# A change to a kernel

A Trainium2 kernel in raw Bass. Each change is traced through the code before it is run; then its result is given, and at the end why.

## The inputs

From the reference program:

~~~python
D_MODEL = 1024
BATCH = 1
SEQ = 512
DEPTH = 1
DEC_BATCH = 8
DEC_SEQ = 1
PAST_LEN = 2048
PAGE_SIZE = 128
HEAD_DIM = 64
GDN_HEADS = 8
FOX_HEADS = 8
GDN_WIDTH = GDN_HEADS * HEAD_DIM
FOX_WIDTH = FOX_HEADS * HEAD_DIM
MIX_WIDTH = GDN_WIDTH + FOX_WIDTH
CONV_WIDTH = 4
GDN_CHUNK = 64
FOX_BLOCK = 128
PROJ_SPLITS = (GDN_WIDTH, GDN_WIDTH, GDN_WIDTH, GDN_WIDTH, GDN_HEADS, GDN_HEADS, FOX_WIDTH, FOX_WIDTH, FOX_WIDTH, FOX_HEADS)
PROJ_WIDTH = 4 * GDN_WIDTH + 2 * GDN_HEADS + 3 * FOX_WIDTH + FOX_HEADS
PEER_HEADS = 8
N_KEYS = 128
N_EXPERTS = N_KEYS * N_KEYS
PEER_TOPK = 16
PEER_DK_HALF = 128
PEER_BLOCK = 256
N_MOD = 6
EPS = 1e-6
kernel_name = 'hymba_gdn_fox_peer_adaln_step'
~~~

The reference program's inputs, by name, type and shape:

~~~text
x_prompt: float32 [1, 512, 1024]
x_sample: float32 [8, 1, 1024]
cache_k: float32 [1, 160, 128, 8, 64]
cache_v: float32 [1, 160, 128, 8, 64]
cache_logf: float32 [1, 160, 128, 8]
state_conv: float32 [1, 8, 3, 1536]
state_delta: float32 [1, 8, 8, 64, 64]
page_table: int32 [8, 16]
c_prompt: float32 [1, 1024]
c_sample: float32 [8, 1024]
w_mod: float32 [1, 1024, 6144]
b_mod: float32 [1, 6144]
w_in: float32 [1, 1024, 3608]
conv_w: float32 [1, 4, 1536]
a_log: float32 [1, 8]
dt_bias: float32 [1, 8]
gdn_norm_w: float32 [1, 64]
fox_fb: float32 [1, 8]
w_out: float32 [1, 1024, 1024]
peer_wq: float32 [1, 1024, 2048]
peer_subkeys: float32 [1, 8, 2, 128, 128]
peer_u: float32 [1, 16384, 1024]
peer_v: float32 [1, 16384, 1024]
final_norm_w: float32 [1024]
~~~

## The kernel

This version passes the check below. Parts that the changes do not touch are left out, as marked.

~~~python
from contextlib import ExitStack
from dataclasses import dataclass
import concourse.bass as bass
from concourse import mybir
F32 = mybir.dt.float32
U32 = mybir.dt.uint32
I32 = mybir.dt.int32
ALU = mybir.AluOpType
ACT = mybir.ActivationFunctionType
AXX = mybir.AxisListType.X
P = 128
D_MODEL, SEQ, NB = 1024, 512, 8
HEADS, HD = 8, 64
WID = HEADS * HD
PAGES = 16
KT = D_MODEL // P
TILES = SEQ // P
TOK = SEQ + NB
CONV = 3 * WID
TAPS = 4
NEXP, NKEY, TOPK, PH = 16384, 128, 16, 8
# ... lines 22 to 27 left out
LATE = 1
# ... lines 29 to 44 left out
def hybrid_decoder_step(nc, a, o):
    ctx = ExitStack()
    with ctx:
        sems = {}
        def S(name):
            if name not in sems:
                sems[name] = ctx.enter_context(nc.semaphore(name))
            return sems[name]
        def sb(name, shape, dt=F32):
            return ctx.enter_context(nc.sbuf_tensor(name, shape, dt))
        def dram(name, shape):
            return nc.dram_tensor(name, shape, F32, kind="Internal").ap()
        ident = sb("ident", [P, P])
# ... lines 58 to 65 left out
        HT = sb("HT", [P, KT, TOK])
        MV = sb("MV", [P, 4, D_MODEL])
        RQ64 = sb("RQ64", [P, 328])
        R1 = sb("R1", [P, 14336])
        R2 = sb("R2", [P, 14700])
        banks = [ctx.enter_context(nc.psum_tensor(f"bank{i}", [P, 512], F32)) for i in range(8)]
        def part(_t, _at, _n, /, **dims):
            v = _t[:, _at:_at + _n]
            if not dims:
                return v
            names = list(dims)
            return v.rearrange(f"row ({' '.join(names)}) -> row {' '.join(names)}", **{k: dims[k] for k in names[1:]})
        GT = part(R1, 0, 6144, t=TILES, c=CONV)
        GZ = [part(R1, 6144 + (t + 3) % TILES * WID, WID) for t in range(TILES)]
# ... lines 80 to 136 left out
        PVA = part(small, 896, 32, b=NB, j=4)
        W = [part(R2, n * 4096, 4096, k=KT, n=512) for n in range(2)]
# ... lines 139 to 145 stand in the diff
        X1 = part(R1, 8320, 2048, n=2, d=D_MODEL)
        LB = [[part(R2, b * 3584 + i * 512, 512, m=4, c=P) for i in range(7)] for b in range(2)]
# ... lines 148 to 155 left out
        def gates_of(i):
            return GZ[i] if i < LATE else LATE_GATES
        H2 = [part(R2, 10240, 1024), MV[:, 3, :]]
        HS2 = part(R2, 12652, 1024)
# ... lines 160 to 168 stand in the diff
        V16 = part(R1, 10880, 32, p=2, n=16)
        I16 = R1[:, 10912:10944].bitcast(U32).rearrange("q (p n) -> q p n", p=2)
        IF = part(R1, 10944, 32, p=2, n=16)
# ... lines 172 to 197 left out
        def h2_rows(t):
            return H2[t % 2] if t < TILES else HS2[0:NB, :]
        def x1_rows(t):
            return X1[:, t % 2, :] if t < TILES else XS1[0:NB, :]
# ... lines 202 to 217 left out
        SS = small[:, 540:560]
# ... lines 219 to 239 left out
        CWN = small[0:48, 896:1024]
# ... lines 241 to 253 left out
        mod_d = dram("mod_d", [9, 6 * D_MODEL])
        scs_d = dram("scs_d", [NB, 2048])
        pick_d = dram("pick_d", [2, NB * PH, TOPK])
        gt_d = dram("gt_d", [TILES, P, CONV])
        gz_d = dram("gz_d", [TILES, P, WID])
        pools = {"A": [0, 1, 2], "V": [3], "D": [4, 5, 6, 7]}
        taken = {"A": 0, "V": 0, "D": 0}
        job_of = {}
        newest = [None]
        last_job = []
        def take_bank(job, pool):
            n = taken[pool]
            taken[pool] += 1
            size = len(pools[pool])
            b = pools[pool][n % size]
            if n >= size:
                nc.tensor.wait_ge(S(f"bank{b}_free"), n // size)
            job_of[job] = (b, n // size + 1)
            newest[0] = job
            return banks[b]
        def full_bank(eng, job):
            b, use = job_of[job]
            eng.wait_ge(S(f"bank{b}_full"), use)
            return banks[b]
        def job_done(eng, job):
            b, use = job_of[job]
            eng.wait_ge(S(f"bank{b}_full"), use)
        def job_read(eng, job):
            b, use = job_of[job]
            eng.wait_ge(S(f"bank{b}_free"), use)
        def full(job):
            return S(f"bank{job_of[job][0]}_full")
        def free(job):
            return S(f"bank{job_of[job][0]}_free")
# ... lines 288 to 298 left out
        before = [next((m for m in range(n - 1, -1, -1) if slot_of[m] == slot_of[n]), None) for n in range(len(chunks))]
# ... lines 300 to 322 left out
            w_parts += [(tile, "wo", c) for c in range(2)] + [(tile, "wq", c) for c in range(4)]
# ... lines 324 to 337 left out
        STEPS = 16
        UNITS = TILES * PH
# ... lines 340 to 364 left out
        def nth_norm(name):
            return 5 + NORMS.index(name)
        def nth_h2(t):
            return 5 + t
        SAMPLES = UNITS
        units = list(range(28)) + [SAMPLES] + list(range(28, UNITS))
        steps_ = [(n, s_) for n in units for s_ in range(NB if n == SAMPLES else STEPS)]
        at_step = {step_: g for g, step_ in enumerate(steps_)}
        AHEAD, BEHIND = 3, 2
        events = range(len(steps_) + BEHIND)
        def step_at(e):
            return steps_[e] if 0 <= e < len(steps_) else (None, None)
# ... lines 377 to 385 left out
        def _(pe):
            def mm(out, lhsT, rhs, start=True, stop=True, sem=None, **k):
                i = nc.tensor.matmul(out, lhsT, rhs, start=start, stop=stop, **k)
                if sem is not None:
                    i.then_inc(sem, 1)
                return i
            def tr(out, in_, sem=None):
                n = in_.shape[0]
                i = nc.tensor.transpose(out, in_, ident[0:n, 0:n])
                if sem is not None:
                    i.then_inc(sem, 1)
# ... lines 397 to 403 left out
            pe.wait_ge(S("silu_c"), 1)
            b = take_bank("cT", "A")
# ... lines 406 to 412 stand in the diff
                b = take_bank(("mod", j), "D")
                for k in range(KT):
# ... lines 415 to 419 left out
            def mod_spread(j):
                pe.wait_ge(S("mod_row"), 4 * j + 4)
                b = take_bank(("mp", j), "A")
                for g in range(4):
                    mm(b[:, g * P:(g + 1) * P], ident[:, 32 * g:32 * g + 1].to_broadcast([P, P]), MR(j), sem=full(("mp", j)) if g == 3 else None)
                b = take_bank(("ms", j), "A")
                for g in range(4):
                    mm(b[0:NB, g * P:(g + 1) * P], ident[:, 32 * g + 1:32 * g + 9], MR(j), sem=full(("ms", j)) if g == 3 else None)
# ... lines 428 to 433 left out
            def first_turn(t):
                n = P if t < 4 else NB
                pe.wait_ge(S("h_ready"), t + 1)
# ... lines 437 to 631 left out
            def decay(i, hb):
                b = take_bank(("dec", i, hb), "D")
                for m, h in enumerate(range(hb, HEADS, 2)):
                    mm(b[:, m * P:(m + 1) * P], G[:, i, h:h + 1].to_broadcast([P, P]), upper[:, :],
                       sem=full(("dec", i, hb)) if m == 3 else None)
# ... lines 637 to 699 left out
            def state_step(i):
                b = take_bank(("dS", i), "D")
                for j in range(4):
                    mm(b[:, j * P:(j + 1) * P], delta(i).kG[:, j * P:(j + 1) * P], delta(i).VN[:, 2 * j:2 * j + 2, :].rearrange("p h d -> p (h d)"),
                       sem=full(("dS", i)) if j == 3 else None)
            def out_turn(i, half):
# ... lines 706 to 710 left out
                job = ("oT", i, half)
# ... lines 712 to 715 left out
            def mix_part(t, c, w, ks, last=None):
                n = P if t < 4 else NB
                job = ("wo", c, t)
# ... lines 719 to 754 left out
            def second_turn(t, half):
# ... lines 756 to 760 left out
                job = ("h2T", t, half)
# ... lines 762 to 764 left out
            def query_part(i, c, j, w, ks):
                n = P if i < TILES - 1 else P + NB
                job = ("qT", i, c, j)
# ... lines 768 to 772 left out
            def scores(i, c):
# ... lines 774 to 776 left out
                for j in range(4):
                    mm(b[:, j * P:(j + 1) * P], QT[:, c * 4 + j, 0:P], KEYT[:, c * 4 + j, :], sem=full(("score", i, c)) if j == 3 else None)
                if i == TILES - 1:
                    b = take_bank(("score", 4, c), "D")
                    for j in range(4):
                        mm(b[0:NB, j * P:(j + 1) * P], QT[:, c * 4 + j, P:P + NB], KEYT[:, c * 4 + j, :], sem=full(("score", 4, c)) if j == 3 else None)
# ... lines 783 to 798 left out
            def head_scores(h):
# ... lines 800 to 802 left out
                for x in range(2):
                    mm(b[:, x * P:(x + 1) * P], QT[:, 2 * h + x, 0:P], KEYT[:, 2 * h + x, :], sem=full(("score", 0, 0, h)) if x else None)
# ... lines 805 to 817 left out
            w = w_slot(pe, 0, "wq", 1)
            for j in range(4):
# ... lines 820 to 827 stand in the diff
                        if j == 4:
                            pe.wait_ge(S("sample_attention"), 1)
                    w = w_slot(pe, i, "wo", c) if q == 0 else W[w_parts.index((i, "wo", c)) % 2]
# ... lines 831 to 862 left out
            def sample_row(t, half):
                b = take_bank(("row", t, half), "D")
                mm(b[:, :], ident[0:NB, t:t + 1].to_broadcast([NB, P]), HS2[0:NB, half * 512:half * 512 + 512], sem=full(("row", t, half)))
# ... lines 866 to 868 left out
            def value_step(g, n, s_):
                t, h = divmod(n, PH)
                k = n * STEPS + s_
# ... lines 872 to 878 stand in the diff
                mm(hi[:, :], DG[:, k % 4, :], UV[g % UN][:, 1536:2048], first, last, S("v_used"))
            def value_pair(g, n, s_):
                t, h = divmod(n, PH)
                k = n * STEPS + s_
# ... lines 883 to 889 stand in the diff
                for bank, at in ((lo, 1024), (hi, 1536)):
                    for b in range(2):
                        mm(bank[64 * b:64 * b + 64, :], DGH[:, (k + b) % 4, :], UV[(g + b) % UN][:, at:at + 512], first, last,
                           S("v_used") if bank is hi else None)
            def sample_step(g, t):
                pe.wait_ge(S("weights"), g + 1)
                if t == 0:
                    take_bank(("ys", 0), "D")
                    take_bank(("ys", 1), "D")
                pe.wait_ge(S(f"uv_in{g % UN}"), 16 * (g // UN + 1))
                for half in range(2):
                    mm(banks[job_of["ys", half][0]][0:NB, :], AM[:, t * 8:t * 8 + 8], UV[g % UN][:, 1024 + half * 512:1536 + half * 512], t == 0, t == NB - 1,
                       S("v_used") if half else None)
            for e in events:
                g = e - BEHIND
                n, s_ = step_at(g)
                if n == SAMPLES:
                    sample_step(g, s_)
                elif n is not None and n >= PAIRED * PH:
# ... lines 909 to 914 stand in the diff
                    sample_row(t, half)
                if step_at(e) == (26, 2):
                    pe.wait_ge(S("picks_in"), 32)
                    b = take_bank("ixT", "D")
                    tr(b[:, 0:8], EISF[0:NB, :])
                    tr(b[:, 8:16], GTS[0:NB, :], full("ixT"))
# ... lines 921 to 927 stand in the diff
            act.wait_ge(S("cT_ready"), 1)
            nc.scalar.sem_inc(free("cT"), 1)
            b = full_bank(act, "cwT")
            A(small[:, 72:120], b[:, 0:48], ACT.Copy).then_inc(free("cwT"), 1)
            def first_root(t):
                n = P if t < 4 else NB
                act.wait_ge(S("sumsq"), t + 1)
                A(SS[0:n, 5 + t:6 + t], SS[0:n, t:t + 1], ACT.Sqrt, scale=1.0 / D_MODEL, bias=EPSB[0:n, :]).then_inc(S("root"), 1)
            def first_turned(t):
                n = P if t < 4 else NB
                for half in range(2):
                    b = full_bank(act, ("hT", t, half))
                    A(HT[:, half * 4:half * 4 + 4, t * P:t * P + n], b[:, 0:4 * n].rearrange("p (k n) -> p k n", k=4),
                      ACT.Copy).then_inc(S("hT_ready"), 1)
                    act.wait_ge(S("hT_ready"), 2 * t + half + 1)
                    act.sem_inc(free(("hT", t, half)), 1)
            first_root(0)
            for j in range(4):
                b = full_bank(act, ("mp", j))
                A(MV[:, j // 2, j % 2 * 512:j % 2 * 512 + 512], b[:, :], ACT.Copy).then_inc(S("mv_in"), 1)
                act.wait_ge(S("mv_in"), 2 * j + 1)
                act.sem_inc(free(("mp", j)), 1)
                b = full_bank(act, ("ms", j))
                A(MV[0:NB, 2 + j // 2, j % 2 * 512:j % 2 * 512 + 512], b[0:NB, :], ACT.Copy).then_inc(S("mv_in"), 1)
                act.wait_ge(S("mv_in"), 2 * j + 2)
                act.sem_inc(free(("ms", j)), 1)
            def sample_rows(job, col, func, scale=1.0):
                b = full_bank(act, job)
                for g in range(4):
                    A(PS[0:NB, col + g * P:col + (g + 1) * P], b[32 * g:32 * g + NB, 0:P], func, scale=scale).then_inc(S("sample_cols"), 1)
                    cols_done[0] += 1
                act.wait_ge(S("sample_cols"), cols_done[0])
                act.sem_inc(free(job), 1)
            cols_done = [0]
            for t in range(5):
                first_turned(t)
                if t < 4:
                    first_root(t + 1)
                    b = full_bank(act, ("fv", t))
                    A(VT[:, t, :], b[:, :], ACT.Copy).then_inc(free(("fv", t)), 1)
            sample_rows(("fq", 4), COL_FQ, ACT.Copy, HD ** -0.5)
            sample_rows(("fv", 4), COL_FV, ACT.Copy)
            for name, dst, scale, col in (("fq", FQ, HD ** -0.5, COL_FQ), ("fk", FK, 1.0, COL_FK)):
                if name == "fk":
                    sample_rows((name, 4), col, ACT.Copy, scale)
                for j in range(4):
                    b = full_bank(act, (name, j))
                    A(dst[:, j, :], b[:, :], ACT.Copy, scale=scale).then_inc(S(name + "_ready"), 1)
                    act.wait_ge(S(name + "_ready"), j + 1)
                    act.sem_inc(free((name, j)), 1)
            for t in range(4):
                b = full_bank(act, ("gz", t))
                A(GZ[t], b[:, :], ACT.Silu).then_inc(free(("gz", t)), 1)
# ... lines 981 to 1070 left out
            def solve_out(i, hb, lv):
# ... lines 1072 to 1074 left out
                A(delta(i).BATCH[hb][0], b[:, :].rearrange("p (m c) -> p m c", m=4), ACT.Copy,
                  scale=1.0 if i < LATE else -1.0).then_inc(free(("T", i, hb, lv)), 1)
            def corrected(i, hb, lv, name):
                b = full_bank(act, (name, i, hb, lv))
                A(delta(i).BATCH[hb][3 if name == "X" else 4], b[:, :].rearrange("p (m c) -> p m c", m=4),
                  ACT.Copy).then_inc(free((name, i, hb, lv)), 1)
            def keys_out(i):
                b = full_bank(act, ("wt", i))
                A(delta(i).WT, b[:, :].rearrange("p (j c) -> p j c", j=4), ACT.Copy).then_inc(free(("wt", i)), 1)
            def values_out(i):
                b = full_bank(act, ("vn", i))
                A(delta(i).VN, b[:, :].rearrange("p (h d) -> p h d", h=8), ACT.Copy).then_inc(free(("vn", i)), 1)
# ... lines 1087 to 1104 left out
            def root(name, t):
                n = P if t < 4 else NB
                act.wait_ge(S("sumsq"), nth_norm(name) + 1)
                A(SS[0:n, 5 + t:6 + t], SS[0:n, t:t + 1], ACT.Sqrt, scale=1.0 / D_MODEL, bias=EPSB[0:n, :]).then_inc(S("root"), 1)
            def second_turned(t, half):
# ... lines 1110 to 1112 left out
                A(HT[:, half * 4:half * 4 + 4, t * P:t * P + n], b[:, 0:4 * n].rearrange("p (k n) -> p k n", k=4),
                  ACT.Copy).then_inc(free(("h2T", t, half)), 1)
            def halves(t):
                low, high = h2_rows(t)[0:64], h2_rows(t)[64:P]
                act.wait_ge(S("h_ready"), nth_h2(t) + 1)
                job_done(act, ("h2T", t, 1))
                if t:
                    act.wait_ge(S("dots"), at_step[t * PH - 1, STEPS - 1] + 1)
                A(H2HIGH[64:P], high, ACT.Copy).then_inc(S("half_rows"), 1)
                A(H2HIGH[0:64], high, ACT.Copy).then_inc(S("half_rows"), 1)
                act.wait_ge(S("half_rows"), 3 * t + 2)
                A(high, low, ACT.Copy).then_inc(S("half_rows"), 1)
            def query_out(i, c, j):
                b = full_bank(act, ("qT", i, c, j))
                if i and j == 0:
                    act.wait_ge(S("picked"), (i - 1) * PH + 2 * c + 2)
                n = P if i < TILES - 1 else P + NB
                A(QT[:, c * 4 + j, 0:n], b[:, 0:n], ACT.Copy).then_inc(free(("qT", i, c, j)), 1)
            def scores_out(i, c):
                b = full_bank(act, ("score", i, c))
# ... lines 1133 to 1142 stand in the diff
                b = full_bank(act, ("key", q))
                A(KEYT[:, q * 4:q * 4 + 4, :], b[:, :].rearrange("p (b n) -> p b n", b=4), ACT.Copy).then_inc(free(("key", q)), 1)
# ... lines 1145 to 1149 left out
            def diagonal(g):
# ... lines 1151 to 1155 left out
                if k >= 4:
                    act.wait_ge(S("v_used"), at_step[divmod(k - 4, STEPS)] + 1)
                dst, ones_ = (DGH, FOLD) if n < PAIRED * PH else (DG, ident[:, :])
                A(dst[:, k % 4, :], ones_, ACT.Copy, scale=AG[:, n % 4, s_:s_ + 1]).then_inc(S("diagonal"), 1)
            def gelu(q):
# ... lines 1161 to 1169 left out
                for x in range(s_, s_ + 2):
                    if n == SAMPLES:
                        A(AM[:, 9 * x:9 * x + 1], DOTS[:, x:x + 1], ACT.Copy, scale=GTT[:, x:x + 1]).then_inc(S("weights"), 1)
                    else:
                        gate = (GATS if n < PAIRED * PH else GAT)[:, n % 4, x:x + 1]
                        A(AG[:, n % 4, x:x + 1], AG[:, n % 4, x:x + 1], ACT.Copy, scale=gate).then_inc(S("weights"), 1)
                diagonal(2 * q)
                diagonal(2 * q + 1)
            def head_scores_out(h):
                b = full_bank(act, ("score", 0, 0, h))
                A(QT[:, 2 * h:2 * h + 2, 0:P], b[:, 0:256].rearrange("p (b n) -> p b n", b=2), ACT.Copy).then_inc(free(("score", 0, 0, h)), 1)
# ... lines 1181 to 1190 left out
            def sample_mix(c):
                b = full_bank(act, ("wo", c, 4))
                for g in range(4):
                    at = c * 512 + g * P
                    A(HS2[0:NB, at:at + P], b[32 * g:32 * g + NB, 0:P], ACT.Copy).then_inc(S("sample_mix"), 1)
                act.wait_ge(S("sample_mix"), 4 * c + 4)
                act.sem_inc(free(("wo", c, 4)), 1)
# ... lines 1198 to 1225 left out
                elif kind == "oT":
                    out_turned(i, 0)
# ... lines 1228 to 1237 stand in the diff
                    gates(n + 1)
                if n is not None and n % PH == 2 and PH < n < SAMPLES and s_ == 9:
                    root(f"f{n // PH - 1}", n // PH - 1)
# ... lines 1241 to 1251 left out
        def _(dve):
            V = nc.vector
            count = [0]
            def step(ins):
                count[0] += 1
                ins.then_inc(S("dve_steps"), 1)
            def settle():
                dve.wait_ge(S("dve_steps"), count[0])
# ... lines 1260 to 1263 left out
            V.tensor_tensor(ident[:, :], E, C, ALU.is_equal).then_inc(S("ident_ready"), 1)
# ... lines 1265 to 1305 left out
                V.tensor_tensor(out, out, sh, ALU.add).then_inc(S("h_ready"), 1)
# ... lines 1307 to 1688 left out
            def state_update(i):
# ... lines 1690 to 1701 left out
                dve.sem_inc(S("state"), 2)
            dve.wait_ge(S("decays"), 3)
            dve.wait_ge(S("values_read"), 16)
            dve.sem_inc(S("sq_free"), 1)
            for i in range(LATE):
# ... lines 1707 to 1711 left out
                for lv in range(7):
# ... lines 1713 to 1721 left out
                    if i == 0:
                        if 2 <= lv <= 4:
                            norm_scale(lv - 1)
                        if 1 <= lv <= 3:
# ... lines 1726 to 1728 left out
                            dve.sem_inc(S("sq_free"), 1)
# ... lines 1730 to 1737 left out
                sample_heads_at(z)
                sample_values_at(z)
# ... lines 1740 to 1745 stand in the diff
                if t == 4:
                    x, h, sh, sc = x.rearrange("p (k c) -> p k c", k=KT), h.rearrange("p (k c) -> p k c", k=KT), SH2S, SC2S
                norm_apply(nth_norm(name), x, h, sh, sc, squares_of(t, n))
            def mix_out(t, c):
                n, g1 = (P, G1) if t < 4 else (NB, G1S)
                cs = slice(c * 512, (c + 1) * 512)
                if c == 0:
                    if t < 4:
                        dve.wait_ge(S(f"x_in{t % 2}"), (48, 32)[t % 2] + 16 * (t // 2 + 1))
# ... lines 1755 to 1761 stand in the diff
                    step(V.tensor_tensor(tmp, tmp, g1[0:n, cs], ALU.mult))
                    settle()
                else:
                    b = full_bank(dve, ("wo", c, t))
                    V.tensor_tensor(tmp, b[0:n, :], g1[0:n, cs], ALU.mult).then_inc(free(("wo", c, t)), 1)
                    job_read(dve, ("wo", c, t))
                step(V.tensor_tensor(x, x, tmp, ALU.add))
                if t == 0:
# ... lines 1770 to 1776 left out
                    else:
                        V.scalar_tensor_tensor(tmp, x, 1.0, x, ALU.mult, ALU.mult, accum_out=SS[:, 0:1]).then_inc(S("sumsq"), 1)
                        dve.wait_ge(S("sumsq"), nth_norm("p0") + 1)
# ... lines 1780 to 1783 left out
            def norm_halves():
                h, r = h2_rows(0), SS[:, 5:6]
                dve.wait_ge(S("root"), nth_norm("p0") + 1)
                step(V.reciprocal(r, r))
                settle()
# ... lines 1789 to 1795 stand in the diff
            dve.wait_ge(S("iota"), 3)
            step(V.tensor_copy(IOTA16, IOTAI))
            step(V.tensor_tensor(FOLD, ident[:, 0:64], ident[:, 64:P], ALU.add))
# ... lines 1799 to 1801 left out
            def picks(n, src, fv, eix, paired=False, split=False):
# ... lines 1803 to 1824 left out
                for rnd in range(2):
# ... lines 1826 to 1831 left out
                    if rnd == 0 and split:
                        yield from experts(rows, n, eix, paired, 0, 8)
                        settle()
                        dve.sem_inc(S("first_picks"), 1)
# ... lines 1836 to 1864 left out
            def prompt_picks(n):
# ... lines 1866 to 1871 left out
                dve.sem_inc(S("picked"), 1)
                yield
            def sample_picks():
# ... lines 1875 to 1878 left out
                dve.sem_inc(S("sample_picks"), 1)
# ... lines 1880 to 1885 left out
            def dot(g):
                n, s_ = steps_[g]
                if n % PH == s_ == 0 and n < UNITS:
                    if n < PAIRED * PH:
                        dve.wait_ge(S("half_rows"), 3 * (n // PH) + 3)
                    else:
                        dve.wait_ge(S("h_ready"), nth_h2(n // PH) + 1)
# ... lines 1893 to 1898 left out
                else:
                    V.scalar_tensor_tensor(u, u, 1.0, H2HIGH if s_ % 2 and n < PAIRED * PH else H2[n // PH % 2], ALU.mult, ALU.mult, accum_out=DOT[:, n % 4, s_:s_ + 1]).then_inc(S("dots"), 1)
            def gate_scale(n):
# ... lines 1902 to 1907 left out
                else:
                    for a_, b in blocks:
                        dst, src_ = slice(64 * a_, 64 * a_ + 64), slice(64 * b, 64 * b + 64)
                        step(V.tensor_scalar(GATS[dst, x, b:16:2], GAT[src_, x, a_:16:2], SUMG[src_, x:x + 1], None, ALU.mult))
# ... lines 1912 to 1923 stand in the diff
                step(V.tensor_tensor(y, y, x1_rows(t), ALU.add))
                settle()
                V.scalar_tensor_tensor(x1_rows(t), y, 1.0, y, ALU.mult, ALU.mult, accum_out=SS[0:n, t:t + 1]).then_inc(S("sumsq"), 1)
            def out_rows(t):
                return H2[t % 2] if t < TILES else HS2[0:NB, :]
            def finish(t):
                n, y = (P if t < 4 else NB), out_rows(t)
# ... lines 1931 to 1937 stand in the diff
                settle()
                V.tensor_scalar(GT64[0:64], GT64[0:64], SUM64[0:64], None, ALU.mult).then_inc(S("sample_picks"), 1)
            def sample_indices():
# ... lines 1941 to 1943 left out
                step(V.memset(AM, 0.0))
                job_read(dve, "ixT")
# ... lines 1946 to 1952 stand in the diff
                    step(V.tensor_tensor(HS2[0:NB, cs], banks[job_of["ys", half][0]][0:NB, :], G2S[0:NB, cs], ALU.mult))
            def post_slot(i, kind, c=0, j=0, q=0):
                if kind == "wo" and q == 3:
# ... lines 1956 to 1962 stand in the diff
                elif kind == "tokens":
# ... lines 1964 to 2023 left out
        def _(pool):
# ... lines 2025 to 2028 left out
            T = nc.gpsimd.tensor_tensor
            n = [0]
            def step(ins):
                n[0] += 1
                ins.then_inc(S("pool_steps"), 1)
                pool.wait_ge(S("pool_steps"), n[0])
# ... lines 2035 to 2076 left out
            def mask(i, hb, lv):
# ... lines 2078 to 2084 left out
                T(M, AT, level[:, lv:lv + 1, :].to_broadcast([P, 4, P]), ALU.mult).then_inc(S(f"level{hb}"), 1)
# ... lines 2086 to 2090 left out
            def gather(g):
# ... lines 2092 to 2098 left out
                if g >= UN:
                    pool.wait_ge(S("v_used"), g - UN + 1)
                idx = IXT[:, s_:s_ + 1] if n == SAMPLES else EIX[:, n % 4, s_:s_ + 1]
                nc.gpsimd.indirect_dma_start(UV[g % UN], None, a["peer_uv"][0], bass.IndirectOffsetOnAxis(ap=idx, axis=0)).then_inc(S(f"uv_in{g % UN}"), 16)
# ... lines 2103 to 2110 left out
        def _(sp):
            def load(dst, src, sem, **k):
                sp.dma_start(dst, src, **k).then_inc(S(sem), 16)
            stored = {}
            def store(dst, src, sem):
                sp.dma_start(dst, src, allow_slow_non_contiguous=src.shape[-1] == 1).then_inc(S(sem), 16)
# ... lines 2117 to 2123 stand in the diff
                    job_done(sp, last_job[before[n]])
                load(slot(name), src, f"ring{slot_of[n]}_loaded")
# ... lines 2126 to 2136 left out
            def x_load(t):
                if t >= 2:
                    sp.wait_ge(S("h_ready"), t - 1)
# ... lines 2140 to 2238 left out
            for sem in ("samp_out", "samples_out"):
                sp.wait_ge(S(sem), stored[sem])
# ... lines 2241 to 2254 left out
            for sem in ("samp_out", "samples_out"):
                sp.wait_ge(S(sem), stored[sem])
            sp.sem_inc(S("psbuf_free"), 1)
# ... lines 2258 to 2264 left out
            def value_pages(n):
# ... lines 2266 to 2275 left out
                if q == 0:
                    if b >= 2:
# ... lines 2278 to 2284 stand in the diff
            for z in range(LEVELS_END):
                if z - 2 in MOD_AT[3:]:
# ... lines 2287 to 2296 left out
                    if max(0, value_turn(n) - (3 if n < 16 else 2)) == z:
                        value_pages(n)
# ... lines 2299 to 2306 stand in the diff
                load(LATE_TOKENS, gt_d[i], "late_in")
                load(LATE_GATES, gz_d[i], "late_in")
# ... lines 2309 to 2311 left out
            def weights_in(m):
                i, name, c = w_parts[m]
                if m >= 2:
                    pi, pname, pc = w_parts[m - 2]
                    job_done(sp, ("qT", pi, pc, 3) if pname == "wq" else ("wo", pc, rows_of(pi)[-1]))
                load(W[m % 2], {"wo": w_out, "wq": wq}[name][:, :, c * 512:(c + 1) * 512], f"w{m % 2}_loaded")
# ... lines 2318 to 2324 stand in the diff
            weights_in(0)
            job_done(sp, ("pt", 7))
            load(KN, a["peer_subkeys"][0].rearrange("h p n c -> n (h p) c"), "keys_in")
            weights_in(1)
# ... lines 2329 to 2336 stand in the diff
            def post_slot(i, kind, c=0, j=0, q=0):
                if kind == "wo" and j == rows_of(i)[-1] and q == 3:
                    weights_in(w_parts.index((i, "wo", c)) + 2)
                elif kind == "wq" and j == 3 and q == 1:
# ... lines 2341 to 2346 stand in the diff
                        weights_in(w_parts.index((i, "wo", c)))
                elif kind == "oT":
                    job_done(sp, ("oT", i, 0))
                    if i + 1 < TILES:
                        late_in(i + 1)
                    else:
# ... lines 2353 to 2356 left out
                        sp.wait_ge(S("state"), 9)
                        for r_ in range(2):
# ... lines 2359 to 2365 stand in the diff
            for n in range(UNITS):
                for s_ in range(STEPS):
                    for slot_ in slots_at.get(n * STEPS + s_, ()):
                        post_slot(*slot_)
                    if n > PH and n % PH == 2 and s_ == 12:
                        tile_out(n // PH - 1)
                        if n // PH + 1 < TILES:
# ... lines 2373 to 2379 stand in the diff
                        sp.wait_ge(S("sample_picks"), 2)
                        store(pick_d[0], EI64[0:64], "picks_out")
                        store(pick_d[1], GT64[0:64], "picks_out")
# ... lines 2383 to 2388 stand in the diff
            sp.wait_ge(S("y_ready"), 5)
            store(o["y_prompt"][0, 3 * P:4 * P, :], H2[1], "y_out")
            for sem, n in stored.items():
                sp.wait_ge(S(sem), n)
# ... lines 2393 to 2415 left out
~~~

## The check

Each version is built for the chip and then run in the instruction-level simulator with its race detector on. The run must end, and the outputs must be finite and agree with the reference within bounds. A version can fail by a data race, a semaphore race, a deadlock, NaN or inf, wrong values, a read of memory that it has not written, or a refusal by the build. The simulator fills memory that was never written with NaN and refuses most reads of bytes that still belong to an earlier tile. The race detector takes semaphore waits and drains, with what follows from them, as order. Queue order serves between TensorE's matmuls and transposes, except in the row-tile case below; on another engine it does not order a compute instruction's write after an earlier compute instruction's read, whatever the distance. It also counts as data races, when nothing orders them, two engines on one PSUM bank and 32-partition quadrant, reads included; two matmuls from different row tiles of one tiling mode into one bank and quadrant; and two Pool instructions in which different Q7 cores both read or both write the same 16 partitions, the cores being counted from each operand's start partition. A wait on an engine's compute instruction covers its earlier compute instructions. Most reads of SBUF or PSUM bytes last written under another tensor's name are refused, padding included.

## Change 1, to the kernel above

~~~diff
--- before.py
+++ after.py
@@ -139,7 +139,9 @@
         QT = part(R1, 0, 16 * (P + NB), b=16, t=P + NB)
         KEYT = part(R1, 2176, 2048, b=16, n=P)
         SH2, SC2 = part(R1, 4224, 1024), part(R1, 5248, 1024)
-        SCS = part(R1, 4224, 2048)
+        SCS = HT[0:NB, :, 0:2 * P]
+        ROWS, SHIFT, SCALE, GATE2, GAIN = HT[64:68, :, 0:P], 0, 1, 2, 3
+        GAINS = HT[0:NB, :, 0:P]
         G1 = part(R1, 6272, 1024)
         G1S = part(R1, 7296, 1024)
         G2S = G1S
@@ -160,9 +162,10 @@
         XS1 = part(R2, 13676, 1024)
         KN = part(SLOT2, 0, 2048, b=16, c=P)
         FLAT = RING[:, :, :].rearrange("p s n -> p (s n)")
-        UV = [part(FLAT, i * 2048, 2048) for i in range(6)] + [part(R1, 12288, 2048), part(R2, 8192, 2048)]
+        UV = [part(FLAT, i * 2048, 2048) for i in range(6)] + [part(R1, 12288, 2048), part(R2, 8192, 2048), part(R1, 4224, 2048),
+                                                          MV[:, 0:2, :].rearrange("p n d -> p (n d)")]
         UN = len(UV)
-        G2, H2HIGH, FW = MV[:, 0, :], MV[:, 1, :], MV[:, 2, :]
+        H2HIGH = MV[:, 2, :]
         FOLD = hide_q[:, 0:64]
         SX = part(R1, 10368, 256, p=2, n=P)
         CAND = R1[:, 10624:10880]
@@ -406,7 +409,7 @@
             for k in range(KT):
                 tr(b[:, k * 9:k * 9 + 9], SC9[0:9, k * P:(k + 1) * P], full("cT") if k == KT - 1 else None)
             b = take_bank("cwT", "A")
-            pe.wait_ge(S("conv_w_in"), 16)
+            pe.wait_ge(S("c_in"), 48)
             tr(b[:, 0:48], CWN, full("cwT"))
             def mod_chunk(j):
                 w = ring_ready(pe, f"mod{j}")
@@ -820,8 +823,17 @@
                 query_part(0, 1, j, w, range(KT))
             job_read(pe, ("key", 1))
             scores(0, 1)
+            def spread(job, r):
+                pe.wait_ge(S("rows_in"), 32)
+                for half in range(2):
+                    b = take_bank((*job, half), "D")
+                    for k in range(4):
+                        mm(b[:, k * P:(k + 1) * P], ident[64:68, 64 + r:65 + r].to_broadcast([4, P]), ROWS[:, 4 * half + k, :],
+                           sem=full((*job, half)) if k == 3 else None)
             def post_slot(i, kind, c=0, j=0, q=0):
-                if kind == "wo":
+                if kind == "rest" and c in (0, 1):
+                    spread(("shift" if c else "scale", i), SHIFT if c else SCALE)
+                elif kind == "wo":
                     if c == q == 0:
                         for half in range(2 if j < 4 else 1):
                             job_read(pe, ("oT", j, half))
@@ -872,7 +884,7 @@
                 lo, hi = banks[(t % 2) * 2], banks[(t % 2) * 2 + 1]
                 first, last = h == 0 and s_ == 0, h == PH - 1 and s_ == STEPS - 1
                 if first and t >= 2:
-                    pe.wait_ge(S("sums_taken"), t - 1)
+                    pe.wait_ge(S("sums_taken"), 2 * (t - 1))
                 pe.wait_ge(S(f"uv_in{g % UN}"), 16 * (g // UN + 1))
                 pe.wait_ge(S("diagonal"), k + 1)
                 mm(lo[:, :], DG[:, k % 4, :], UV[g % UN][:, 1024:1536], first, last)
@@ -883,7 +895,7 @@
                 lo, hi = banks[(t % 2) * 2], banks[(t % 2) * 2 + 1]
                 first, last = h == 0 and s_ == 0, h == PH - 1 and s_ == STEPS - 2
                 if first and t >= 2:
-                    pe.wait_ge(S("sums_taken"), t - 1)
+                    pe.wait_ge(S("sums_taken"), 2 * (t - 1))
                 for b in range(2):
                     pe.wait_ge(S(f"uv_in{(g + b) % UN}"), 16 * ((g + b) // UN + 1))
                 pe.wait_ge(S("diagonal"), k + 2)
@@ -909,6 +921,11 @@
                     value_step(g, n, s_)
                 elif n is not None and g % 2 == 0:
                     value_pair(g, n, s_)
+                m, x = step_at(e)
+                if m is not None and m % PH == 2 and m > PH and x in (5, 10):
+                    spread(("gain" if x == 10 else "gate2", m // PH - 1), GAIN if x == 10 else GATE2)
+                elif m == UNITS - 1 and x in (8, 10):
+                    spread(("gain" if x == 10 else "gate2", TILES - 1), GAIN if x == 10 else GATE2)
                 for slot_ in slots_of(e):
                     post_slot(*slot_)
                 for t, half in rows_at(e):
@@ -921,7 +938,7 @@
         @block.scalar
         def _(act):
             A = nc.scalar.activation
-            act.wait_ge(S("c_in"), 32)
+            act.wait_ge(S("c_in"), 48)
             A(SC9[0:9, :], C9[0:9, :], ACT.Silu).then_inc(S("silu_c"), 1)
             b = full_bank(act, "cT")
             A(small[:, 0:72], b[:, 0:72], ACT.Copy).then_inc(S("cT_ready"), 1)
@@ -1133,10 +1150,10 @@
                 A(QT[:, c * 4:c * 4 + 4, 0:P], b[:, :].rearrange("p (b n) -> p b n", b=4), ACT.Copy).then_inc(free(("score", i, c)), 1)
                 if i == TILES - 1:
                     b = full_bank(act, ("score", 4, c))
-                    A(SCS[0:NB, c * 512:(c + 1) * 512], b[0:NB, :], ACT.Copy).then_inc(free(("score", 4, c)), 1)
+                    A(SCS[:, 2 * c:2 * c + 2, :], b[0:NB, :].rearrange("p (k c) -> p k c", k=2), ACT.Copy).then_inc(free(("score", 4, c)), 1)
             out_turned(0, 0)
             out_turned(4, 0)
-            act.wait_ge(S("spilled"), 16 * (TILES - LATE))
+            act.wait_ge(S("spilled"), 32 * (TILES - LATE))
             act.wait_ge(S("sumsq"), nth_norm("p0") + 1)
             A(SS[:, 5:6], SS[:, 0:1], ACT.Sqrt, scale=1.0 / D_MODEL, bias=SS[:, 11:12]).then_inc(S("root"), 1)
             for q in range(4):
@@ -1228,10 +1245,21 @@
             def sample_row(t, half):
                 b = full_bank(act, ("row", t, half))
                 A(H2B[:, t, half * 512:half * 512 + 512], b[:, :], ACT.Copy).then_inc(free(("row", t, half)), 1)
+            def sums_copied(t):
+                act.wait_ge(S("v_used"), at_step[(t + 1) * PH - 1, STEPS - 1] + 1)
+                for half in range(2):
+                    A(H2[t % 2][:, half * 512:(half + 1) * 512], banks[(t % 2) * 2 + half][:, :], ACT.Copy).then_inc(S("sums_taken"), 1)
             for e in events:
                 n, s_ = step_at(e)
                 if n is not None and n % PH == s_ == 0 and 0 < n < PAIRED * PH:
                     halves(n // PH)
+                if n is not None and n % PH == 2 and PH < n < SAMPLES and s_ == 4:
+                    sums_copied(n // PH - 1)
+                if (n, s_) == (UNITS - 1, 9):
+                    act.wait_ge(S("y_out"), 16 * (TILES - 1))
+                    for half in range(2):
+                        b = full_bank(act, ("gate2", TILES - 1, half))
+                        A(H2[0][:, half * 512:(half + 1) * 512], b[:, :], ACT.Copy).then_inc(free(("gate2", TILES - 1, half)), 1)
                 if e % 2 and n is not None:
                     gelu(e // 2)
                 if n is not None and n + 1 < UNITS and s_ == 6:
@@ -1740,6 +1768,23 @@
             settle()
             job_read(dve, ("pt", 7))
             V.tensor_copy(HT[:, 4:8, SEQ:TOK], PVA.rearrange("p b j -> p j b")).then_inc(S("sample_attention"), 1)
+            def norm_tile(t):
+                x, h, r = x1_rows(t), h2_rows(t), SS[:, 5 + t:6 + t]
+                dve.wait_ge(S("root"), nth_norm(f"p{t}") + 1)
+                step(V.reciprocal(r, r))
+                settle()
+                for c in range(2):
+                    cs = slice(c * 512, (c + 1) * 512)
+                    b = full_bank(dve, ("scale", t, c))
+                    V.scalar_tensor_tensor(h[:, cs], x[:, cs], r, b[:, :], ALU.mult, ALU.mult).then_inc(free(("scale", t, c)), 1)
+                for c in range(2):
+                    cs = slice(c * 512, (c + 1) * 512)
+                    b = full_bank(dve, ("shift", t, c))
+                    job_read(dve, ("scale", t, c))
+                    V.tensor_tensor(h[:, cs], h[:, cs], b[:, :], ALU.add).then_inc(free(("shift", t, c)), 1)
+                for c in range(2):
+                    job_read(dve, ("shift", t, c))
+                dve.sem_inc(S("h_ready"), 1)
             def norm_second(name, t):
                 n = P if t < 4 else NB
                 x, h, sh, sc = x1_rows(t), h2_rows(t), SH2[0:n], SC2[0:n]
@@ -1755,7 +1800,7 @@
                     if t in (2, 3):
                         dve.wait_ge(S("y_out"), 16 * (t - 1))
                     if t == 4:
-                        dve.wait_ge(S("g1_in"), 32)
+                        dve.wait_ge(S("g1_in"), 48)
                 tmp, x = h2_rows(t)[:, cs], x1_rows(t)[:, cs]
                 if t == 4:
                     job_read(dve, ("wo", c, t))
@@ -1789,7 +1834,7 @@
                 for c, sem in enumerate((S("first_half"), S("h_ready"))):
                     cs = slice(c * 512, (c + 1) * 512)
                     V.scalar_tensor_tensor(h[:, cs], h[:, cs], r, SH2[:, cs], ALU.mult, ALU.add).then_inc(sem, 1)
-            dve.wait_ge(S("g1_first"), 16)
+            dve.wait_ge(S("g1_in"), 16)
             mix_out(0, 0)
             mix_out(0, 1)
             norm_halves()
@@ -1912,12 +1957,21 @@
                 settle()
                 dve.sem_inc(S("gates_scaled"), 1)
             def sums_out(t):
-                dve.wait_ge(S("g2_in"), 32)
+                if t < TILES - 1:
+                    dve.wait_ge(S("sums_taken"), 2 * t + 2)
+                    for half in range(2):
+                        b = full_bank(dve, ("gate2", t, half))
+                        y = H2[t % 2][:, half * 512:(half + 1) * 512]
+                        V.tensor_tensor(y, y, b[:, :], ALU.mult).then_inc(free(("gate2", t, half)), 1)
+                    for half in range(2):
+                        job_read(dve, ("gate2", t, half))
+                    return
                 dve.wait_ge(S("v_used"), at_step[(t + 1) * PH - 1, STEPS - 1] + 1)
                 for half in range(2):
-                    step(V.tensor_tensor(H2[t % 2][:, half * 512:(half + 1) * 512], banks[(t % 2) * 2 + half][:, :], G2[:, half * 512:(half + 1) * 512], ALU.mult))
-                settle()
-                dve.sem_inc(S("sums_taken"), 1)
+                    cs = slice(half * 512, (half + 1) * 512)
+                    job_read(dve, ("gate2", t, half))
+                    step(V.tensor_tensor(H2[t % 2][:, cs], banks[(t % 2) * 2 + half][:, :], H2[0][:, cs], ALU.mult))
+                settle()
             def residual(t):
                 n, y = (P if t < 4 else NB), out_rows(t)
                 settle()
@@ -1931,7 +1985,18 @@
                 dve.wait_ge(S("root"), nth_norm(f"f{t}") + 1)
                 step(V.reciprocal(SS[0:n, 5 + t:6 + t], SS[0:n, 5 + t:6 + t]))
                 settle()
-                V.scalar_tensor_tensor(y, y, SS[0:n, 5 + t:6 + t], FW[0:n], ALU.mult, ALU.mult).then_inc(S("y_ready"), 1)
+                if t == 4:
+                    dve.wait_ge(S("rows_in"), 48)
+                    y = y.rearrange("p (k c) -> p k c", k=KT)
+                    V.scalar_tensor_tensor(y, y, SS[0:n, 5 + t:6 + t], GAINS, ALU.mult, ALU.mult).then_inc(S("y_ready"), 1)
+                    return
+                for half in range(2):
+                    b = full_bank(dve, ("gain", t, half))
+                    cs = slice(half * 512, (half + 1) * 512)
+                    V.scalar_tensor_tensor(y[:, cs], y[:, cs], SS[0:n, 5 + t:6 + t], b[:, :], ALU.mult, ALU.mult).then_inc(free(("gain", t, half)), 1)
+                for half in range(2):
+                    job_read(dve, ("gain", t, half))
+                dve.sem_inc(S("y_ready"), 1)
             def sample_gates():
                 dve.wait_ge(S("sample_exp"), 1)
                 step(V.reciprocal(SUM64[0:64], SUM64[0:64]))
@@ -1946,7 +2011,7 @@
                 settle()
                 dve.sem_inc(S("sample_gates"), 1)
             def sample_sums():
-                dve.wait_ge(S("g2_in"), 48)
+                dve.wait_ge(S("g1_in"), 64)
                 dve.wait_ge(S("v_used"), at_step[SAMPLES, NB - 1] + 1)
                 for half in range(2):
                     cs = slice(half * 512, (half + 1) * 512)
@@ -1956,7 +2021,7 @@
                     mix_out(j, c)
                 elif kind == "rest":
                     if c == 1:
-                        norm_second(f"p{i}", i)
+                        norm_tile(i)
                     elif c == 3 and i == TILES - 1:
                         dve.wait_ge(S("mv2_in"), 64)
                         norm_second("p4", 4)
@@ -2117,7 +2182,7 @@
                 stored[sem] = stored.get(sem, 0) + 16
             load(C9[0:1, :], a["c_prompt"], "c_in")
             load(C9[1:9, :], a["c_sample"], "c_in")
-            load(CWN, a["conv_w"][0].rearrange("j (b c) -> (j b) c", c=P), "conv_w_in")
+            load(CWN, a["conv_w"][0].rearrange("j (b c) -> (j b) c", c=P), "c_in")
             def chunk(n):
                 name, src = chunks[n]
                 if before[n] is not None:
@@ -2278,7 +2343,7 @@
                         job_done(sp, ("pv", b - 2))
                     load(VNEW[:, (b % 2) * 512:(b % 2) * 512 + 512], o["v_sample"][0, b:b + 1, 0].rearrange("b h d -> b (h d)"), f"vnew_in{b % 2}")
             for t in range(LATE, TILES):
-                store(gz_d[t], GZ[t], "gates_out")
+                store(gz_d[t], GZ[t], "spilled")
             def tokens_out(t):
                 sp.wait_ge(S("normed"), t + 1)
                 store(gt_d[t], GT[:, t, :], "spilled")
@@ -2299,8 +2364,8 @@
                 if z == FOX_STEPS:
                     for sem in ("mod_out0", "mod_out1"):
                         sp.wait_ge(S(sem), 256)
-                    sp.wait_ge(S("gates_out"), 16 * (TILES - LATE))
-                    load(G1, mod_d[0:1, 2 * D_MODEL:3 * D_MODEL].to_broadcast([P, D_MODEL]), "g1_first")
+                    sp.wait_ge(S("spilled"), 16 * (TILES - LATE))
+                    load(G1, mod_d[0:1, 2 * D_MODEL:3 * D_MODEL].to_broadcast([P, D_MODEL]), "g1_in")
                 if z in (37, 38):
                     tokens_out(z - 36)
             def late_in(i):
@@ -2318,7 +2383,7 @@
             tokens_out(3)
             job_done(sp, ("vn", 0))
             tile_in(0)
-            sp.wait_ge(S("spilled"), 16 * (TILES - LATE))
+            sp.wait_ge(S("spilled"), 32 * (TILES - LATE))
             for i, dst in enumerate((SH2, SC2)):
                 load(dst, mod_d[0:1, (3 + i) * D_MODEL:(4 + i) * D_MODEL].to_broadcast([P, D_MODEL]), "mv2_in")
             job_done(sp, ("dS", 0))
@@ -2329,8 +2394,6 @@
             sp.wait_ge(S("gdn_out"), 1)
             job_done(sp, ("oT", 3, 1))
             tile_in(1)
-            load(G2, mod_d[0:1, 5 * D_MODEL:6 * D_MODEL].to_broadcast([P, D_MODEL]), "g2_in")
-            load(FW, a["final_norm_w"].rearrange("(o d) -> o d", o=1).to_broadcast([P, D_MODEL]), "g2_in")
             late_in(LATE)
             for m in range(2, 4):
                 weights_in(m)
@@ -2341,6 +2404,10 @@
                     m = w_parts.index((i, "wq", c)) + 2
                     if m < len(w_parts) and (w_parts[m][0] == i or w_parts[m][0] < LATE):
                         weights_in(m)
+                elif kind == "tokens" and i == 1 and c == 0:
+                    job_done(sp, ("qT", 0, 3, 3))
+                    load(ROWS[0:3], mod_d[0:1, 3 * D_MODEL:6 * D_MODEL].rearrange("o (r k c) -> (o r) k c", r=3, k=KT), "rows_in")
+                    load(ROWS[3:4], a["final_norm_w"].rearrange("(o k c) -> o k c", o=1, k=KT), "rows_in")
                 elif kind == "dS":
                     job_done(sp, ("dS", i))
                     for c in range(2):
@@ -2359,7 +2426,7 @@
                             store(o["delta_prompt"][0, 0].rearrange("(j a) d e -> a d j e", a=2)[r_], ST[r_ * HD:r_ * HD + HD, :, r_ * HD:r_ * HD + HD], "results_out")
                 elif kind == "turn" and c == 4 and j == 0:
                     sp.wait_ge(S("h_ready"), nth_h2(4) + 1)
-                    load(G2S[0:NB], mod_d[1:9, 5 * D_MODEL:6 * D_MODEL], "g2_in")
+                    load(G2S[0:NB], mod_d[1:9, 5 * D_MODEL:6 * D_MODEL], "g1_in")
             def tile_out(t):
                 sp.wait_ge(S("y_ready"), t + 1)
                 store(o["y_prompt"][0, t * P:(t + 1) * P, :], H2[t % 2], "y_out")
@@ -2373,7 +2440,7 @@
                             tile_in(n // PH + 1)
                     if n == 22 and s_ == 8:
                         job_read(sp, ("score", 4, 3))
-                        store(scs_d, SCS[0:NB, :], "picks_out")
+                        store(scs_d.rearrange("b (k c) -> b k c", k=KT), SCS, "picks_out")
                         sp.wait_ge(S("picks_out"), 16)
                         load(P64[0:64].rearrange("p a n -> p (a n)"), scs_d.rearrange("b (h x) -> (b h) x", h=PH), "scores_in")
                     if n == 25 and s_ == 10:
@@ -2383,6 +2450,7 @@
                         sp.wait_ge(S("picks_out"), 48)
                         load(EISF[0:NB], pick_d[0].rearrange("(b h) k -> b (h k)", h=PH), "picks_in")
                         load(GTS[0:NB], pick_d[1].rearrange("(b h) k -> b (h k)", h=PH), "picks_in")
+                        load(GAINS, a["final_norm_w"].rearrange("(o k c) -> o k c", o=1, k=KT).to_broadcast([NB, KT, P]), "rows_in")
                     if n == 29 and s_ == 12:
                         sp.wait_ge(S("y_ready"), 4)
                         store(o["y_sample"][:, 0, :], HS2[0:NB, :], "results_out")
~~~

### Trace

1. The diff, hunk by hunk.
 - Views: `SCS`, `ROWS` and `GAINS` move into `HT`. `UV` grows from 8 to 10 slots (R1 4224..6271 and `MV[:, 0:2]`). `H2HIGH` moves to `MV[:, 2, :]`. `G2` and `FW` go.
 - PE: `cwT` waits `c_in` 48. New `spread` takes two D banks and four matmuls per bank. `sums_taken` counts two per tile. New spreads run at units 10, 18, 26 and at unit 31.
 - ACT: `c_in` 48, new `SCS` layout, `spilled` 96, new `sums_copied`, and a copy of gate2 to `H2[0]` at (31, 9).
 - DVE: `norm_tile`, `sums_out`, `finish` read spread rows from PSUM. `g1_first` and `g2_in` fold into `g1_in`.
 - SP: `gates_out` folds into `spilled`. `ROWS` and `GAINS` load on `rows_in`. The `G2` and `FW` loads go.

2. `c_in`: three loads of 16 give 48, and both readers now wait 48, the full sum. Sharing one semaphore is harmless for these three loads, since only the total is awaited.

3. `spilled`: three `gz` stores give 48 and `tokens_out(1..3)` give 48, so 32*(TILES-LATE) = 96 is the total. The earlier wait of 48 stands at `z == FOX_STEPS`, while tokens go out at z = 37 and 38. Could a token store help meet 48? Inside one z the `FOX_STEPS` test comes first, so for `FOX_STEPS` up to 37 only gz stores have been issued. The value of `FOX_STEPS` is left out, so this stays open.

4. `g1_in`: the first load makes 16 and DVE waits 16. Two further increments must bring 48 for t == 4, and `G2S` brings 64. The two middle loads are left out; the old `g1_in` count 32 agrees with the new 48. The printed SP start-up code issues no other `g1_in` load beside the first.

5. `ROWS` operands. `ident[64:68, 64+r:65+r]` is one only at partition 64+r, so row r is broadcast to 128 outputs, with K = 4 at row tile 64. Both operands start at partition 64. `ROWS[:, 4*half+k, :]` is [4, 128], four pieces filling 512 columns of one bank. All four matmuls are in one row tile, and `take_bank` waits for the previous reader, so no mix of row tiles arises there.

6. `ROWS` memory. It takes `HT` columns 0..127 on partitions 64..67, loaded after `job_done(sp, ("qT", 0, 3, 3))`, the last query of tile 0. `rows_in` reaches 32 for rows 0..3. `GAINS` uses partitions 0..7 of the same columns and brings 48. `GAINS` follows `picks_out` 48, which covers the store that reads `SCS`.

7. `SCS`: c writes `SCS[:, 2*c:2*c+2, :]`, 2 x 256 = 512 elements. For c = 0 and c = 3 this is k 0..1 and 6..7. `scs_d` viewed with k = 8 gives 256 per k, so flat order is kept. The columns are those of tiles 0 and 1, while tile 3 and the samples use 384..519.

8. New UV slots. Slot 8 lies over `SH2`/`SC2`, now used only by tile 0 among the prompt tiles (`mix_out` and `norm_halves`); the gather's index comes from picks that DVE makes after that. Slot 9 lies over `MV` rows 0 and 1, which `G2` and `H2HIGH` no longer use. `H2HIGH` on row 2 takes over `FW`'s place. Some gather waits are left out.

9. Tile sums. `sums_copied(t)` waits `v_used` to the last step, then ACT copies two banks, each incrementing `sums_taken`: values 2, 4, 6 for t = 0, 1, 2. PE at t = 2 waits 2 and at t = 3 waits 4. DVE waits 2t+2, then multiplies an SBUF row by a PSUM row, one PSUM input each. For t = 3 the other PSUM operand is avoided through the copy in `H2[0]`, written after `y_out` 48.

10. Bank accounting of the new D takes. `take_bank` does `nc.tensor.wait_ge(S(f"bank{b}_free"), n // size)` with size 4, so every earlier use of a bank must have added one to its free semaphore. At units 10, 18 and 26 `sums_out` frees both gate2 banks and `finish` frees both gain banks. `ixT` at (26, 2) has a reader awaited by `job_read(dve, "ixT")`.

11. Which D jobs never free? `sample_step` takes `("ys", 0)` and `("ys", 1)`. Their reader is `sample_sums`, printed whole: `step(V.tensor_tensor(HS2[0:NB, cs], banks[job_of["ys", half][0]][0:NB, :], ...))`. That increments `dve_steps` only. `free(("ys", half))` is incremented nowhere in it.

12. Does anything after ys need those banks? Order in `units`: 0..27, SAMPLES, 28..31. Sample steps are g = 448..455, so ys is taken at event 450. Unit 31 begins at 456 + 48 = 504. The new branch fires at x = 8 (event 512) and x = 10 (event 514).

13. Let ys take D numbers N and N+1. With no other take, `gate2` of tile 3 takes N+2 and N+3, and `gain` takes N+4 and N+5. Number N+4 falls on the bank of ys 0 and waits `(N+4)//4 = N//4 + 1`. Uses before ys contributed N//4 frees. Ys contributes none, so the count stays one short. N+5 is the same for ys 1.

14. Could intermediate takes change that? Any further D job after ys only brings the rotation to those banks sooner; four takes visit all four banks. Could the caller of `sample_sums` release the banks? Its lines are left out. The diff adds no release, and the earlier end of the kernel, with no printed D take near its tail, gave no need for one.

15. Consequence. PE stops at event 514 before the gain matmuls. At that event it has issued `value_pair` or `value_step` up to g = 512, step 8 of unit 31; steps to 15 never run. So `v_used` never reaches the last value, and DVE's `sums_out(3)` waits for ever. DVE also lacks `("gain", 3, 0)`, and SP lacks `y_ready` 5. No other engine can supply the missing free increment from what is printed.

16. Remaining places. `sample_sums` waits `g1_in` 64, with `G2S` loaded after h_ready of the sample rows. `finish(4)` reads `GAINS` as [8, 8, 128], matching the rearranged y. `norm_tile` waits the scale reads before adding shift in place, and it releases `h_ready` after both shift reads. None of these comes ahead of step 13 with a certain fault.

17. Weighing: the `FOX_STEPS` overlap in step 3 is only possible and rests on an unseen constant. The missing release of the ys banks is met on every schedule once gain for tile 3 asks for them, save for an unseen increment in the caller. The forecast is a hang with TensorE waiting on a bank's free semaphore.

Verdict before the run: it deadlocks (chance of passing: 17 in 100).

### Result

The version deadlocked.

~~~text
DeadlockException: Deadlock detected!
simulate(): machine quiescent with 38 timeline(s) still parked — deadlock:
  Core 0: DVE waits for PE, PE waits for DVE.
  Core 0: DVE is stuck at I-15331 (EventSemaphore, just before kernel.py:1973): v_used (Sem155) is 513 and must be >= 520. PE I-6492 (Matmult, kernel.py:391) would add 1, but comes 10 instructions after I-6480, where PE is stuck; 6 
~~~

## Trying a fix

Steps 10 to 15 found this fault. `v_used` at 513 instead of 520 puts PE in event 514, just past g = 512, and DVE in `sums_out(3)`. PE waits for DVE: the gain take needs the free count that `sample_sums` never gives the ys banks. The message is cut after "6".

~~~diff
--- before.py
+++ after.py
@@ -2016,5 +2016,7 @@
                 for half in range(2):
                     cs = slice(half * 512, (half + 1) * 512)
-                    step(V.tensor_tensor(HS2[0:NB, cs], banks[job_of["ys", half][0]][0:NB, :], G2S[0:NB, cs], ALU.mult))
+                    V.tensor_tensor(HS2[0:NB, cs], banks[job_of["ys", half][0]][0:NB, :], G2S[0:NB, cs], ALU.mult).then_inc(free(("ys", half)), 1)
+                for half in range(2):
+                    job_read(dve, ("ys", half))
             def post_slot(i, kind, c=0, j=0, q=0):
                 if kind == "wo" and q == 3:
~~~

Each ys read now adds the missing count to its bank, so both gain takes pass and PE reaches 520. The two `job_read` waits replace the step count that the settle in `residual(4)` relied on. The repair needs `sample_sums` to run before `sums_out(3)`; the waits for `y_ready` 4 and 5 on SP make that likely. Last-tile code that never ran may hide a race or wrong values, but its counts and reads look sound. Chance of passing: 84 in 100.

The patched version deadlocked.

~~~text
DeadlockException: Deadlock detected!
simulate(): machine quiescent with 7 timeline(s) still parked — deadlock:
  Core 0: DVE is stuck at I-15346 (TensorScalarPtr, kernel.py:1996): bank4_full (Sem108) is 113 and must be >= 114. Everything found on this core that adds to it has run; PE I-6483 (Matmult, kernel.py:391) is the last in program order.
  Core 0: PL is stuck at I-21690 (EventSemaphore, just after kernel.py:2169): barrier_Pool_Activation_PE_DVE_SP_gather (Sem96) is 2 and must be >= 4. SP I-21687 (Drain) would add 1, but comes 7 instructions after I-21665, where SP is stuck; 1 more instruction would add to it.
  Core 0: PE is stuck at I-21684 (EventSemaphore, just after kernel.py:391): barrier_Pool_Activation_PE_DVE_SP_release (Sem97) is 0 and must be >= 1. PL I-21691 (EventSemaphore) would add 4, but comes 1 instruction after I-21690, where PL is stuck.
[cut]
~~~

### A second try, on top of the first

The run shows that the first patch was needed but fell short: PE now passes the gain take and ends in the final barrier, while DVE stops at line 1996, which is likely the gain read of `finish(3)`. It waits for `bank4_full` 114, the count has stopped at 113, and PE has issued every increment. The same two ys jobs are the cause. `take_bank` numbers each as a use of its bank, but the matmuls of `sample_step` add only to `v_used`, never to `full(("ys", half))`. The gain job four takes later on the same bank expects one more than PE can give. The change's gain spread first exposed this. A repair can add one full count to each ys bank when its sums are complete. PE can do that after waiting for its own last sample matmul, so `v_used` keeps its count. The message is marked as cut.

~~~diff
--- before.py
+++ after.py
@@ -913,4 +913,8 @@
                     mm(banks[job_of["ys", half][0]][0:NB, :], AM[:, t * 8:t * 8 + 8], UV[g % UN][:, 1024 + half * 512:1536 + half * 512], t == 0, t == NB - 1,
                        S("v_used") if half else None)
+                if t == NB - 1:
+                    pe.wait_ge(S("v_used"), at_step[SAMPLES, NB - 1] + 1)
+                    for half in range(2):
+                        pe.sem_inc(full(("ys", half)), 1)
             for e in events:
                 g = e - BEHIND
~~~

Both ys uses now add one full and one free count, so `bank4_full` reaches 114 and the other gain bank gains its missing count too. PE waits for 456 steps of `v_used`, all issued before the wait, so that wait cannot block. The new increments precede the gain matmuls on PE and follow every earlier full count. What remains is a race or wrong values in the tail that has not run, or in output compared only at the end. Chance of passing: 86 in 100.

The patched version passed the check.

The run confirms that the ys banks lacked both a free and a full count; the patched version was not run on a chip. The patch cures the fault and keeps the whole change. It adds one wait, of PE for its own last sample matmul. The first forecast's "its counts and reads look sound" was false, since the full count was short. That `sample_sums` runs before `sums_out(3)` was inferred from SP's waits, the caller being left out.

## Why change 1 failed

The rule comes from the code. `take_bank` and `job_of` number every take as one use of its bank, so each use owes one free count before the bank is taken again, and one full count before a later job on it can be read. The ys jobs paid neither: they signalled through `v_used` and `dve_steps`. Before the change no printed D take followed ys, which hid both debts.

A chip would hang as well: the Trainium skill's page on debugging hangs lists unsatisfiable semaphore waits as a cause.

The trace in hindsight. Steps 11 to 13 decided it, and they hold. Step 11 covered only half of the debt: ys raised no full count either, so the gain read on DVE also fell short, as the second run showed.

Step 13 assumed "With no other take", and step 14 rested on the left-out caller of `sample_sums`; the result settles both in favour of the hang. Step 3's doubt about `FOX_STEPS` rested on a left-out value; the patched version, which leaves those lines alone, shows no race there.

To carry over. When a change adds bank takes late in a kernel whose waits count uses per bank, check every earlier use of the banks that are now taken again, even the formerly last one: its free count must come in total to exactly one, and so must its full count where a later job on the bank is awaited by that count.
